# Token mixer of gated recurrence, forgetting attention and windowed pooling

A Trainium2 kernel in Tile, and a series of changes to it. Each change is traced through the code, then its result is given.

The kernel normalises and projects `x`, runs a gated recurrence and a pooling branch, then computes softmax attention with cumulative forget decay for 32 (group, head) pairs, each 512 queries by `4 * g + 4` key blocks. In the attention phase the main loop issues one `scores` call per step and, three steps later, the matching `values`. The generator `max_steps` runs ahead: per head it loads queries into slot `n % NQ` of `QMs`, `QQs` and `QBs`, takes row maxima by matmul and `V.tensor_reduce`, and places the negated maxima as two F16 parts in `QBs[i][64:66]`, which rows 64 and 65 of `KA` multiply by 256. The list `deadlines` sets at which step each `next(maxs)` happens, always before that step's `scores`. Semaphores follow the order in which the code writes the accesses, so this interleaving decides which data a `scores` call reads.

## The inputs

The reference program's inputs, by name, type and shape:

~~~text
x: float32 [1, 2048, 1024]
lower_bounds: float32 [1, 256]
pre_norm_g: float32 [1, 1024]
w_in: float32 [1, 1024, 3592]
hgrn_norm_g: float32 [1, 256]
fox_f_bias: float32 [1, 8]
pool_w: float32 [1, 4, 64, 64]
pool_scale: float32 [1, 256]
w_out: float32 [1, 1024, 1024]
post_norm_g: float32 [1, 1024]
~~~

## The kernel

This version passes the check below.

~~~python
import math
from contextlib import ExitStack
import concourse.bass as bass
import concourse.tile as tile
from concourse import mybir
from concourse.bass import ds, ts
from concourse.masks import make_identity
from concourse._compat import with_exitstack
F16 = mybir.dt.float16
BF16 = mybir.dt.bfloat16
F32 = mybir.dt.float32
I32 = mybir.dt.int32
I8 = mybir.dt.int8
AF = mybir.ActivationFunctionType
ALU = mybir.AluOpType
AX = mybir.AxisListType
PSUM = bass.MemoryType.PSUM
T = 2048
D = 1024
P = 128
NT = T // P
KC = D // P
GT = 512
NG = T // GT
EPS = 1e-6
TINY = 1e-30
SW = 256.0
SH = 16.0
INV = 1.0 / (SW * SH)
SM = 16.0
SV = 16.0
LEVELS = (64, 32, 16, 8, 4, 2)
WK = 2
NQ = 4
LEAD = 6
LAG = 3
GCPRE = 8
RATE = 0.67
POOL_LV = (64, 32, 16, 8, 4, 2)
LOGP = math.log(256.0)
NEG = -1e30
QA, FA, IA, GA, UB, GB, QC, KCOL, VC, GC, FC = (
    0, 256, 512, 768, 1024, 1280, 1536, 2048, 2560, 3072, 3584)
@with_exitstack
def kernel_body(
    ctx: ExitStack,
    tc: tile.TileContext,
    x, lower_bounds, pre_norm_g, w_in, hgrn_norm_g, fox_f_bias,
    pool_w, pool_scale, w_out, post_norm_g,
    out,
):
    nc = tc.nc
    V, S, G, PE = nc.vector, nc.scalar, nc.gpsimd, nc.tensor
    xf = x[0]
    outf = out[0]
    win = w_in[0]
    wout = w_out[0]
    cp = ctx.enter_context(tc.tile_pool(name="cp", bufs=1))
    spool = ctx.enter_context(tc.tile_pool(name="spool", bufs=3))
    S.preload_act_table_set("natural_log_exp_and_others")
    idf = cp.tile([P, P], F32, tag="idf", name="idf")
    make_identity(nc, idf)
    cneg = cp.tile([P, 8], F32, tag="cneg", name="cneg")
    G.memset(cneg, -0.5)
    g256 = cp.tile([P, KC], F32, tag="g256", name="g256")
    nc.scalar.dma_start(g256, pre_norm_g.rearrange("o (k p) -> p (o k)", p=P), allow_slow_non_contiguous=True)
    V.tensor_scalar(g256, g256, SW, None, op0=ALU.mult)
    fcs = cp.tile([P, NT, 8], F32, tag="fcs", name="fcs")
    chi = cp.tile([P, P], F16, tag="chi", name="chi")
    clo = cp.tile([P, P], F16, tag="clo", name="clo")
    biasg = cp.tile([P, NG, P], F32, tag="biasg", name="biasg")
    cref8 = cp.tile([P, NG, 8], F32, tag="cref8", name="cref8")
    qh_d = tc.dram_tile([4, P, T], F16, name="qh_d")
    ql_d = tc.dram_tile([4, P, T], F16, name="ql_d")
    kh_d = tc.dram_tile([4, P, T], F16, name="kh_d")
    kl_d = tc.dram_tile([4, P, T], F16, name="kl_d")
    na_d = tc.dram_tile([T, 256], F32, name="na_d")
    gc_d = tc.dram_tile([T, 512], F32, name="gc_d")
    c_d = tc.dram_tile([2, 8, T], F16, name="c_d")
    mh_d = tc.dram_tile([T, 6 * P], F16, name="mh_d")
    ml_d = tc.dram_tile([T, 6 * P], F16, name="ml_d")
    bh_d = tc.dram_tile([NT, P, 2, P], F16, name="bh_d")
    bl_d = tc.dram_tile([NT, P, 2, P], F16, name="bl_d")
    state = {"step": 0}
    phA = ExitStack()
    hpool = phA.enter_context(tc.tile_pool(name="hpool", bufs=1, reuse_waits="tile"))
    wpool = phA.enter_context(tc.tile_pool(name="wpool", bufs=3, reuse_waits="tile"))
    phP = ExitStack()
    psA = phP.enter_context(tc.tile_pool(name="psA", bufs=1, space=PSUM, reuse_waits="tile"))
    hTh = hpool.tile([P, KC, T], F16, tag="hTh", name="hTh")
    hTl = hpool.tile([P, KC, T], F16, tag="hTl", name="hTl")
    def pj(name):
        return psA.tile([P, 512], F32, tag="pj", name=name, bufs=2)
    def pm(name):
        return psA.tile([P, 512], F32, tag="pm", name=name, bufs=6)
    def load_w(segs, name, pool=None, hi_eng=None):
        n = sum(w for _, w in segs)
        pool = pool or wpool
        wh = pool.tile([P, KC, n], F16, tag="wh", name=f"wh_{name}")
        wl = pool.tile([P, KC, n], F16, tag="wl", name=f"wl_{name}")
        for q in range(KC // WK):
            st = wpool.tile([P, WK, n], F32, tag="wst", name=f"wst_{name}_{q}", bufs=3)
            o = 0
            for c0, w in segs:
                nc.sync.dma_start(st[:, :, o:o + w],
                                  win[q * WK * P:(q + 1) * WK * P, c0:c0 + w].rearrange("(k p) c -> p k c", p=P))
                o += w
            for kk in range(WK):
                k = q * WK + kk
                if hi_eng is None:
                    S.activation(wh[:, k, :], st[:, kk, :], AF.Copy, bias=0.0, scale=g256[:, k:k + 1])
                else:
                    hi_eng.tensor_scalar(wh[:, k, :], st[:, kk, :], g256[:, k:k + 1], 1.0, op0=ALU.mult, op1=ALU.mult)
                V.scalar_tensor_tensor(wl[:, k, :], st[:, kk, :], g256[:, k:k + 1], wh[:, k, :],
                                       op0=ALU.mult, op1=ALU.subtract)
        return wh, wl
    def proj_cm(ps, w, c0, g):
        wh, wl = w
        tok = ds(g * GT, GT)
        i = 0
        for a, b in ((wh, hTh), (wl, hTh), (wh, hTl)):
            for k in range(KC):
                PE.matmul(ps, a[:, k, c0:c0 + P], b[:, k, tok], start=i == 0, stop=i == 3 * KC - 1)
                i += 1
    def proj_tm(ps, w, c0, n, t):
        wh, wl = w
        tok = ds(t * P, P)
        i = 0
        for k in range(KC):
            for a, b in ((hTh, wh), (hTh, wl), (hTl, wh)):
                PE.matmul(ps, a[:, k, tok], b[:, k, c0:c0 + n], start=i == 0, stop=i == 3 * KC - 1)
                i += 1
    def x_load(xpool, t, tag="xt"):
        xt = (xpool if tag == "xt" else ap).tile([P, D], F32, tag=tag, name=f"xt{t}", bufs=1 if tag == "xt" else 2)
        nc.sync.dma_start(xt, xf[t * P:(t + 1) * P, :])
        ss = xpool.tile([P, 4], F32, tag="ss", name=f"ss{t}", bufs=2)
        xh = xpool.tile([P, D], F16, tag="xh", name=f"xh{t}", bufs=2)
        xl = xpool.tile([P, D], F16, tag="xl", name=f"xl{t}", bufs=2)
        S.activation(xh.bitcast(BF16), xt, AF.Square, bias=0.0, scale=1.0, accum_out=ss[:, 0:1])
        V.tensor_scalar(ss[:, 1:2], ss[:, 0:1], 1.0 / (D * SH * SH), EPS / (SH * SH),
                        op0=ALU.mult, op1=ALU.add)
        G.tensor_tensor(ss[:, 2:3], ss[:, 1:2], cneg[:, 0:1], op=ALU.pow)
        S.activation(xh, xt, AF.Copy, bias=0.0, scale=ss[:, 2:3])
        V.scalar_tensor_tensor(xl, xt, ss[:, 2:3], xh, op0=ALU.mult, op1=ALU.subtract)
        tok = ds(t * P, P)
        nc.sync.dma_start_transpose(hTh[:, :, tok], xh)
        nc.sync.dma_start_transpose(hTl[:, :, tok], xl)
    xs = ExitStack()
    ap = xs.enter_context(tc.tile_pool(name="apool", bufs=2, side="right", reuse_waits="tile"))
    def tok_i(t, wi, va):
        tt = t % 4
        pi = pj(f"pi{t}")
        proj_tm(pi[:, :264], wi, 0, 264, t)
        S.activation(va[:, tt, :], pi[:, :256], AF.Copy, bias=0.0, scale=INV)
        S.activation(fcs[:, t, :], pi[:, 256:264], AF.Copy, bias=0.0, scale=INV)
    def t512(tag, nm, bufs=2):
        return ap.tile([P, GT], F32, tag=tag, name=nm, bufs=bufs)
    def tmp(nm):
        return t512("tmp", nm, 4)
    def hgrn_f(g, ct, wf):
        u = f"_{g}_{ct}"
        pf = pj(f"pf{u}")
        proj_cm(pf, wf, ct * P, g)
        z, E = tmp(f"z{u}"), tmp(f"E{u}")
        S.activation(E, pf, AF.Abs, bias=0.0, scale=INV)
        S.activation(z, pf, AF.Copy, bias=0.0, scale=INV)
        S.activation(E, E, AF.Exp, bias=0.0, scale=-1.0)
        S.activation(E, E, AF.Ln, bias=1.0, scale=1.0)
        sg = tmp(f"sg{u}")
        V.scalar_tensor_tensor(sg, z, 0.0, E, op0=ALU.min, op1=ALU.subtract)
        G.tensor_tensor(z, sg, z, op=ALU.subtract)
        S.activation(z, z, AF.Exp, bias=0.0, scale=1.0)
        k = t512("k", f"k{u}")
        G.tensor_scalar(k, z, lbt[:, 4 + ct:5 + ct], 1.0, op0=ALU.mult, op1=ALU.mult)
        V.tensor_scalar(E, sg, -43.0, None, op0=ALU.max)
        S.activation(E, E, AF.Exp, bias=0.0, scale=-1.0)
        S.activation(E, E, AF.Ln, bias=lbt[:, 4 + ct:5 + ct], scale=lbt[:, 2 + ct:3 + ct])
        V.tensor_tensor(E, E, sg, op=ALU.add)
        V.tensor_scalar(E, E, lbt[:, 6 + ct:7 + ct], None, op0=ALU.max)
        b = t512("b", f"b{u}")
        V.tensor_tensor_scan(b, d0, E, initial=0.0, op0=ALU.mult, op1=ALU.add)
        lfo = sg
        G.tensor_tensor(lfo.rearrange("p (n two) -> p n two", two=2),
                        E.rearrange("p (n two) -> p n two", two=2),
                        odd.unsqueeze(1).to_broadcast([P, GT // 2, 2]), op=ALU.mult)
        q_d, k_d = t512("Qd", f"Qd{u}"), t512("Kd", f"Kd{u}")
        S.activation(k_d, lfo, AF.Exp, bias=0.0, scale=-1.0)
        S.activation(q_d, lfo, AF.Exp, bias=0.0, scale=1.0)
        G.tensor_tensor(k_d, k_d, k, op=ALU.mult)
        kk = t512("khat", f"khat{u}")
        bt = b.rearrange("p (n t) -> p n t", t=P)
        G.tensor_tensor(kk.rearrange("p (n t) -> p n t", t=P), bt[:, :, P - 1:P].to_broadcast([P, 4, P]), bt, op=ALU.subtract)
        S.activation(kk, kk, AF.Exp, bias=0.0, scale=1.0)
        G.tensor_tensor(kk, kk, k, op=ALU.mult)
        e = t512("qhat", f"qhat{u}")
        S.activation(e, b, AF.Exp, bias=0.0, scale=1.0)
        el = ap.tile([P, 4], F32, tag="el", name=f"el{u}", bufs=2)
        V.tensor_copy(el, e.rearrange("p (n t) -> p n t", t=P)[:, :, P - 1])
        return dict(k=k, b=b, qd=q_d, kd=k_d, kk=kk, qh=e, el=el)
    def hgrn_q(g, ct, wq, f):
        u = f"_{g}_{ct}"
        pq = pj(f"pq{u}")
        proj_cm(pq, wq, ct * P, g)
        th = tmp(f"th{u}")
        V.tensor_scalar(th, pq, INV, -80.0, op0=ALU.mult, op1=ALU.max)
        S.activation(th, th, AF.Exp, bias=0.0, scale=-1.0)
        V.tensor_scalar(th, th, 1.0, None, op0=ALU.add)
        V.reciprocal(th, th)
        qs = t512("qs", f"qs{u}")
        V.tensor_tensor(qs, th, pq, op=ALU.mult)
        G.tensor_tensor(f["qd"], f["qd"], qs, op=ALU.mult)
        G.tensor_tensor(f["qh"], f["qh"], qs, op=ALU.mult)
        f["qs"] = qs
    def hgrn_unit(g, ct, feats, va):
        f = feats.pop((g, ct))
        k, b, qs = f["k"], f["b"], f["qs"]
        u = f"_{g}_{ct}"
        at = ap.tile([P, 2, 4, P], F32, tag="at", name=f"at{u}", bufs=2)
        for hh in range(2):
            r = ds(64 * hh, 64)
            pd = pm(f"pd{u}_{hh}")
            for tt in range(4):
                tok = ds(tt * P, P)
                PE.matmul(pd[:, tok], f["kd"][r, tok], f["qd"][r, tok], start=tt == 0, stop=tt == 3, skip_group_check=True)
            V.tensor_tensor(at[:, hh], pd.rearrange("p (t s) -> p t s", t=4),
                            mdiag.unsqueeze(1).to_broadcast([P, 4, P]), op=ALU.mult)
        pk = pm(f"pk{u}")
        for tt in range(4):
            PE.transpose(pk[:, tt * P:(tt + 1) * P], f["kk"][:, tt * P:(tt + 1) * P], idf)
        khT = t512("khT", f"khT{u}", 1)
        S.activation(khT, pk, AF.Copy, bias=0.0, scale=1.0)
        yield "B"
        for li, h in enumerate(LEVELS):
            X = t512("X", f"X{u}_{h}", 4)
            Z = Zs[zc[0] % NZ]
            zc[0] += 1
            bv = b.rearrange("p (n two h) -> p n two h", two=2, h=h)
            Xv = X.rearrange("p (n two h) -> p n two h", two=2, h=h)
            n = GT // (2 * h)
            mid = bv[:, :, 0, h - 1:h].to_broadcast([P, n, h])
            E1 = G if h in POOL_LV else V
            E1.tensor_tensor(Xv[:, :, 1, :], bv[:, :, 1, :], mid, op=ALU.subtract)
            E1.tensor_tensor(Xv[:, :, 0, :], mid, bv[:, :, 0, :], op=ALU.subtract)
            S.activation(X, X, AF.Exp, bias=0.0, scale=1.0)
            qv = qs.rearrange("p (t n two h) -> p t n two h", t=4, two=2, h=h)
            kv = k.rearrange("p (n two h) -> p n two h", two=2, h=h)
            X5 = X.rearrange("p (t n two h) -> p t n two h", t=4, two=2, h=h)
            V.tensor_tensor(Xv[:, :, 0, :], Xv[:, :, 0, :], kv[:, :, 0, :], op=ALU.mult)
            for hh in range(2):
                r = slice(64 * hh, 64 * hh + 64)
                V.tensor_tensor(Z[r, :, hh, :].rearrange("p t (n h) -> p t n h", h=h), X5[r, :, :, 1, :], qv[r, :, :, 1, :], op=ALU.mult)
            pl = pm(f"pl{u}_{h}")
            plv = pl.rearrange("p (t u c) -> p t u c", t=4, u=2)
            for tt in range(4):
                PE.matmul(plv[:, tt].rearrange("p u c -> p (u c)"), X[:, tt * P:(tt + 1) * P], Z[:, tt].rearrange("p u c -> p (u c)"),
                          start=tt == 0, stop=tt == 3, skip_group_check=True)
            nb = 64 // h
            for hh in range(2):
                dst = at[:, hh].rearrange("p t (n two h) -> p t n two h", two=2, h=h)[:, :, :, 1, :]
                V.copy_predicated(dst, masks[h].rearrange("p (n h) -> p n h", h=h).unsqueeze(1).to_broadcast([P, 4, nb, h]),
                                  plv[:, :, hh].rearrange("p t (n h) -> p t n h", h=h))
            if li == 1:
                pu = pm(f"pu{u}")
                for tt in range(4):
                    PE.matmul(pu[:, tt * P:(tt + 1) * P], khT[:, tt * P:(tt + 1) * P], va[:, tt, ct * P:(ct + 1) * P],
                              start=tt == 0, stop=tt == 3, skip_group_check=True)
                olds = []
                for tt in range(4):
                    old = Sst[ct][Scur[ct] % NS]
                    Scur[ct] += 1
                    new = Sst[ct][Scur[ct] % NS]
                    olds.append(old)
                    for hh in range(2):
                        r = slice(64 * hh, 64 * hh + 64)
                        V.scalar_tensor_tensor(new[r, r], old[r, r], f["el"][r, tt:tt + 1],
                                               pu[r, tt * P + 64 * hh:tt * P + 64 * hh + 64], op0=ALU.mult, op1=ALU.add)
            if li == 3:
                po = pm(f"po{u}")
                for tt in range(4):
                    PE.matmul(po[:, tt * P:(tt + 1) * P], f["qh"][:, tt * P:(tt + 1) * P], olds[tt], start=tt == 0, stop=False,
                              skip_group_check=True)
            if li % 2 == 1:
                yield "L"
        for tt in range(4):
            for hh in range(2):
                c = 64 * hh
                PE.matmul(po[:, tt * P + c:tt * P + c + 64], at[:, hh, tt, :], va[:, tt, ct * P + c:ct * P + c + 64],
                          start=False, stop=(tt == 3 and hh == 1), skip_group_check=True)
        sq = tmp(f"sq{u}")
        S.activation(sq, po, AF.Square, bias=0.0, scale=1.0)
        rs = ap.tile([P, 16], F32, tag="rs", name=f"rs{u}", bufs=2)
        V.tensor_reduce(rs[:, 0:8], sq.rearrange("p (u v) -> p u v", v=64), op=ALU.add, axis=AX.X)
        V.tensor_scalar(rs[:, 0:8], rs[:, 0:8], 1.0 / 64, EPS / (INV * INV), op0=ALU.mult, op1=ALU.add)
        G.tensor_tensor(rs[:, 8:16], rs[:, 0:8], cneg, op=ALU.pow)
        ma = t512("ma", f"ma{u}", 1)
        V.tensor_tensor(ma.rearrange("p (u v) -> p u v", v=64), po.rearrange("p (u v) -> p u v", v=64),
                        rs[:, 8:16].unsqueeze(2).to_broadcast([P, 8, 64]), op=ALU.mult)
        nc.sync.dma_start(na_d[g * GT:(g + 1) * GT, ct * P:(ct + 1) * P].rearrange("(t p) c -> p t c", p=P),
                          ma.rearrange("p (t c) -> p t c", t=4))
        yield "D"
    def split(pool, src, scale, nm, n=GT):
        hi = pool.tile([P, GT], F16, tag="sph", name=f"{nm}h")[:, :n]
        lo = pool.tile([P, GT], F16, tag="spl", name=f"{nm}l")[:, :n]
        S.activation(hi, src, AF.Copy, bias=0.0, scale=scale)
        if scale == 1.0:
            V.tensor_tensor(lo, src, hi, op=ALU.subtract)
        else:
            V.scalar_tensor_tensor(lo, src, scale, hi, op0=ALU.mult, op1=ALU.subtract)
        return hi, lo
    def store_cm(src, ct, g):
        for v, dst in zip(split(spool, src, 1.0, f"mb{ct}_{g}_"), (bh_d, bl_d)):
            nc.sync.dma_start(dst[4 * g:4 * g + 4, :, ct, :].rearrange("t p c -> p t c"),
                              v.rearrange("p (t c) -> p t c", t=4))
    def store_tm(src, slot, g):
        for v, dst in zip(split(spool, src, 1.0, f"mx{slot}_{g}_"), (mh_d, ml_d)):
            nc.sync.dma_start(dst[g * GT:(g + 1) * GT, slot * P:(slot + 1) * P].rearrange("(t p) c -> p t c", p=P),
                              v.rearrange("p (t c) -> p t c", t=4))
    def kq_chunk(nm, half, c, g, w, hd, ld):
        ps = pj(f"p{nm}{half}{c}{g}")
        proj_cm(ps, w, c * P, g)
        hi, lo = split(spool, ps, INV, f"{nm}{half}{c}{g}")
        ct = 2 * half + c
        nc.sync.dma_start(hd[ct, :, g * GT:(g + 1) * GT], hi)
        nc.sync.dma_start(ld[ct, :, g * GT:(g + 1) * GT], lo)
    def kq_blocks():
        todo = [("k", KCOL, 1, kh_d, kl_d), ("q", QC, 0, qh_d, ql_d), ("q", QC, 1, qh_d, ql_d)]
        ws = [load_w([(todo[0][1] + 256, 256)], "k1")]
        yield
        for n, (nm, base, half, hd, ld) in enumerate(todo):
            if n + 1 < len(todo):
                nx = todo[n + 1]
                ws.append(load_w([(nx[1] + 256 * nx[2], 256)], f"{nx[0]}{nx[2]}"))
            else:
                ws.append(load_w([(GA, 256)], "ga"))
            for c in range(2):
                for g in range(NG):
                    kq_chunk(nm, half, c, g, ws[n], hd, ld)
                    yield
        state["wga"] = ws[-1]
    xstk = ExitStack()
    gwp = xstk.enter_context(tc.tile_pool(name="gwp", bufs=1, side="right", reuse_waits="tile"))
    xpool = xstk.enter_context(tc.tile_pool(name="xpool", bufs=2, side="right", reuse_waits="tile"))
    units = [(g, ct) for g in range(NG) for ct in range(2)]
    def new_tokens(g):
        return ap.tile([P, 4, 256], F32, tag="va", name=f"va{g}", bufs=2)
    toks = {0: new_tokens(0)}
    x_load(xpool, 0)
    wi = load_w([(IA, 256), (FC, 8)], "i", hi_eng=G)
    x_load(xpool, 1, "at")
    x_load(xpool, 2, "at")
    tok_i(0, wi, toks[0])
    x_load(xpool, 3)
    tok_i(1, wi, toks[0])
    wf = load_w([(FA, 256)], "f")
    tok_i(2, wi, toks[0])
    tok_i(3, wi, toks[0])
    lbt = ap.tile([P, 8], F32, tag="lbt", name="lbt", bufs=1)
    nc.sync.dma_start(lbt[:, 0:2], lower_bounds.rearrange("o (c p) -> p (o c)", p=P), allow_slow_non_contiguous=True)
    lb_e = ap.tile([P, 2], F32, tag="lb_e", name="lb_e", bufs=1)
    V.tensor_tensor(lb_e, lbt[:, 0:2], lbt[:, 0:2], op=ALU.subtract)
    S.activation(lb_e, lb_e, AF.Exp, bias=0.0, scale=1.0)
    lb_r = ap.tile([P, 2], F32, tag="lb_r", name="lb_r", bufs=1)
    V.reciprocal(lb_r, lb_e)
    V.tensor_tensor(lb_e, lb_e, lb_r, op=ALU.mult)
    V.tensor_tensor(lbt[:, 2:4], lb_e, lb_e, op=ALU.subtract)
    V.tensor_scalar(lbt[:, 4:6], lbt[:, 2:4], -1.0, 1.0, op0=ALU.mult, op1=ALU.add)
    V.tensor_scalar(lb_e, lbt[:, 2:4], 2.0 ** -50, None, op0=ALU.max)
    V.tensor_scalar(lb_r, lbt[:, 2:4], TINY, 2.0 ** -50, op0=ALU.max, op1=ALU.min)
    S.activation(lb_e, lb_e, AF.Ln, bias=0.0, scale=1.0)
    S.activation(lb_r, lb_r, AF.Ln, bias=0.0, scale=2.0 ** 50)
    V.tensor_tensor(lbt[:, 6:8], lb_e, lb_r, op=ALU.add)
    d0 = ap.tile([P, GT], F32, tag="d0", name="d0", bufs=1)
    G.memset(d0, 1.0)
    G.memset(d0.rearrange("p (n t) -> p n t", t=P)[:, :, 0:1], 0.0)
    odd = ap.tile([P, 2], F32, tag="odd", name="odd", bufs=1)
    G.memset(odd[:, 0:1], 0.0)
    G.memset(odd[:, 1:2], 1.0)
    masks = {}
    for h in LEVELS:
        m = ap.tile([P, 64], I8, tag=f"m{h}", name=f"m{h}", bufs=1)
        nb = 64 // h
        G.memset(m, 1)
        G.affine_select(out=m, in_=m, pattern=[[-2 * h, nb], [0, h]], compare_op=ALU.is_ge,
                        fill=0, base=0, channel_multiplier=1)
        G.affine_select(out=m, in_=m, pattern=[[2 * h, nb], [0, h]], compare_op=ALU.is_ge,
                        fill=0, base=h - 1, channel_multiplier=-1)
        masks[h] = m
    mdiag = ap.tile([P, P], F32, tag="mdiag", name="mdiag", bufs=1)
    G.memset(mdiag, 1.0)
    G.affine_select(out=mdiag, in_=mdiag, pattern=[[-2, 64], [0, 2]], compare_op=ALU.is_ge,
                    fill=0.0, base=0, channel_multiplier=1)
    G.affine_select(out=mdiag, in_=mdiag, pattern=[[1, P]], compare_op=ALU.is_ge,
                    fill=0.0, base=0, channel_multiplier=-1)
    wq = load_w([(QA, 256)], "q")
    feats = {units[0]: hgrn_f(0, 0, wf)}
    idh = cp.tile([P, P], F16, tag="idh", name="idh")
    V.tensor_copy(idh, idf)
    idb = cp.tile([P, P], BF16, tag="idb", name="idb")
    V.tensor_copy(idb, idf)
    negq = cp.tile([P, P], BF16, tag="negq", name="negq")
    G.memset(negq, 0.0)
    G.affine_select(out=negq, in_=negq, pattern=[[-1, P]], compare_op=ALU.is_ge,
                    fill=NEG, base=0, channel_multiplier=1)
    negk = cp.tile([P, P], BF16, tag="negk", name="negk")
    G.memset(negk, 0.0)
    G.affine_select(out=negk, in_=negk, pattern=[[1, P]], compare_op=ALU.is_ge,
                    fill=NEG, base=0, channel_multiplier=-1)
    NS = 5
    Sst, Scur = [], [0, 0]
    for ct in range(2):
        Sst.append([])
        for i in range(NS):
            s0 = ap.tile([P, P], F32, tag=f"S{ct}_{i}", name=f"S{ct}_{i}", bufs=1)
            V.memset(s0, 0.0)
            Sst[ct].append(s0)
    NZ = 3
    Zs = []
    for i in range(NZ):
        z = ap.tile([P, 4, 2, 64], F32, tag=f"Z{i}", name=f"Z{i}", bufs=1)
        G.memset(z, 0.0)
        Zs.append(z)
    zc = [0]
    x_load(xpool, 4)
    x_load(xpool, 5)
    hgrn_q(0, 0, wq, feats[units[0]])
    wk0 = load_w([(KCOL, 256)], "k0", pool=gwp)
    x_load(xpool, 6)
    x_load(xpool, 7)
    prev = None
    kq = None
    for n, (g, ct) in enumerate(units):
        nxt = units[n + 1] if n + 1 < len(units) else None
        def fill(j):
            if ct == 0 and g + 1 < NG:
                t = 4 * (g + 1) + j
                if j == 0:
                    toks[g + 1] = new_tokens(g + 1)
                tok_i(t, wi, toks[g + 1])
                if g + 2 < NG and j % 2:
                    x_load(xpool, 4 * (g + 2) + j // 2)
            elif ct == 1:
                if j % 2 == 0:
                    kq_chunk("k", 0, j // 2, g, wk0, kh_d, kl_d)
                elif g + 2 < NG:
                    x_load(xpool, 4 * (g + 2) + 2 + j // 2)
            else:
                next(kq)
        gen = hgrn_unit(g, ct, feats, toks[g])
        if n == 5:
            kq = kq_blocks()
            next(kq)
        if nxt:
            feats[nxt] = hgrn_f(nxt[0], nxt[1], wf)
        else:
            next(kq)
        if prev:
            next(prev)
        if nxt:
            hgrn_q(nxt[0], nxt[1], wq, feats[nxt])
        else:
            next(kq)
        next(gen)
        fill(0)
        fill(1)
        next(gen)
        fill(2)
        next(gen)
        fill(3)
        next(gen)
        prev = gen
    next(kq)
    next(kq)
    next(prev)
    xstk.close()
    xs.close()
    vp = ctx.enter_context(tc.tile_pool(name="vp", bufs=1, side="right", reuse_waits="tile"))
    Vt = vp.tile([P, NT, 8, 130], F16, tag="Vt", name="Vt")
    G.memset(Vt[:, :, :, 64:65], SV)
    K2, KA = [None] * NG, [None] * NG
    for c in range(2):
        K2[c] = vp.tile([P, 8, GT], F16, tag=f"K2_{c}", name=f"K2_{c}")
        KA[c] = vp.tile([P, 8, GT], F16, tag=f"KA_{c}", name=f"KA_{c}")
    QMs, QQs, QBs = [], [], []
    for i in range(NQ):
        qm = vp.tile([P, GT], F16, tag=f"QM{i}", name=f"QM{i}")
        G.memset(qm[64:68], 256.0)
        G.memset(qm[64:66], 0.0)
        qb = vp.tile([P, GT], F16, tag=f"QB{i}", name=f"QB{i}")
        G.memset(qb[64:68], 0.0)
        QMs.append(qm)
        QBs.append(qb)
        QQs.append(vp.tile([P, GT], F16, tag=f"QQ{i}", name=f"QQ{i}"))
    bs = ExitStack()
    fp = bs.enter_context(tc.tile_pool(name="fpool", bufs=1, side="right", reuse_waits="tile"))
    def fgates():
        fb = fp.tile([P, 8], F32, tag="fb", name="fb")
        nc.sync.dma_start(fb, fox_f_bias[0:1, :].to_broadcast([P, 8]))
        iot = fp.tile([P, P], I32, tag="iot", name="iot")
        G.iota(iot, pattern=[[1, P]], base=P, channel_multiplier=-1)
        V.tensor_scalar(iot, iot, 7, None, op0=ALU.bitwise_and)
        dlt = fp.tile([P, P], F32, tag="dlt", name="dlt")
        V.tensor_scalar(dlt, iot, 0, None, op0=ALU.is_equal)
        A0 = fp.tile([P, P], F32, tag="A0", name="A0")
        G.affine_select(out=A0, in_=dlt, pattern=[[1, P]], compare_op=ALU.is_ge, fill=0.0, base=-8, channel_multiplier=-1)
        V.tensor_tensor(fcs, fcs, fb.unsqueeze(1).to_broadcast([P, NT, 8]), op=ALU.add)
        fz = fcs.rearrange("p n h -> p (n h)")
        ea = fp.tile([P, P], F32, tag="ea", name="ea")
        S.activation(ea, fz, AF.Abs, bias=0.0, scale=1.0)
        S.activation(ea, ea, AF.Exp, bias=0.0, scale=-1.0)
        S.activation(ea, ea, AF.Ln, bias=1.0, scale=1.0)
        V.scalar_tensor_tensor(ea, fz, 0.0, ea, op0=ALU.min, op1=ALU.subtract)
        Bs, Ls = [], []
        for g in range(NG):
            Bg = fp.tile([P, P], F32, tag=f"B{g}", name=f"B{g}")
            G.affine_select(out=Bg, in_=dlt, pattern=[[0, P]], compare_op=ALU.is_ge, fill=0.0,
                            base=32 * g - 1, channel_multiplier=-1)
            Lg = fp.tile([P, P], F32, tag=f"L{g}", name=f"L{g}")
            V.tensor_tensor(Lg, A0, Bg, op=ALU.subtract)
            Bs.append(Bg)
            Ls.append(Lg)
        ones = fp.tile([P, P], F32, tag="ones", name="ones")
        G.memset(ones, 1.0)
        yield
        p1 = pm("fT")
        PE.transpose(p1[:, :P], ea, idf)
        lfT = fp.tile([P, P], F32, tag="lfT", name="lfT")
        V.tensor_copy(lfT, p1[:, :P])
        cw = fp.tile([P, P], F32, tag="cw", name="cw")
        V.tensor_tensor_scan(cw, ones, lfT, initial=0.0, op0=ALU.mult, op1=ALU.add)
        totb = fp.tile([P, P], F32, tag="totb", name="totb")
        V.tensor_scalar(totb, ones, cw[:, P - 1:P], None, op0=ALU.mult)
        yield
        pdl = pm("dl")
        pcr = pm("cr")
        for g in range(NG):
            PE.matmul(pdl[:, g:g + 1], Ls[g], totb[:, 0:1], start=g == 0, stop=g == NG - 1, skip_group_check=True)
            PE.matmul(pcr[:, 8 * g:8 * g + 8], totb, Bs[g][:, 0:8], start=g == 0, stop=g == NG - 1, skip_group_check=True)
        dl = fp.tile([P, NG], F32, tag="dl", name="dl")
        V.tensor_copy(dl, pdl[:, :NG])
        V.tensor_scalar(cref8.rearrange("p g h -> p (g h)"), pcr[:, :32], 8.0, None, op0=ALU.mult)
        crs = []
        for g in range(NG):
            cr = fp.tile([P, P], F32, tag=f"crel{g}", name=f"crel{g}")
            V.tensor_scalar(cr, cw, dl[:, g:g + 1], None, op0=ALU.add)
            crs.append(cr)
        c32 = fp.tile([P, P], F32, tag="c32", name="c32")
        V.tensor_scalar(c32, crs[0], -1.0 / 32, None, op0=ALU.mult)
        V.tensor_copy(chi, c32)
        V.tensor_tensor(clo, c32, chi, op=ALU.subtract)
        for i, src in enumerate((chi, clo)):
            nc.sync.dma_start(c_d[i].rearrange("h (t c) -> t h c", c=P), src)
        yield
        pb = pm("pbias")
        for g in range(NG):
            PE.transpose(pb[:, g * P:(g + 1) * P], crs[g], idf)
        V.tensor_scalar(biasg.rearrange("p g c -> p (g c)"), pb, -1.0, LOGP, op0=ALU.mult, op1=ALU.add)
        yield
    fg = fgates()
    i = 0
    for _ in kq:
        if i % 3 == 0:
            next(fg, None)
        i += 1
    for _ in fg:
        pass
    bs.close()
    bp = bs.enter_context(tc.tile_pool(name="bpool", bufs=2, side="right", reuse_waits="tile"))
    pscl = bp.tile([P, 2], F32, tag="pscl", name="pscl", bufs=1)
    nc.sync.dma_start(pscl, pool_scale.rearrange("o (c p) -> p (o c)", p=P), allow_slow_non_contiguous=True)
    V.tensor_scalar(pscl, pscl, SM * INV * 0.5, None, op0=ALU.mult)
    def kload(c):
        G.memset(KA[c][64:68], 256.0)
        tok = ds(c * GT, GT)
        nc.sync.dma_start(KA[c][66:68], c_d[:, :, tok])
        nc.sync.dma_start(KA[c][0:64], kh_d[:, :, tok].rearrange("c (e p) t -> p (c e) t", p=64))
        nc.sync.dma_start(K2[c][0:64], kh_d[:, :, tok].rearrange("c (e p) t -> p (c e) t", p=64))
        nc.sync.dma_start(K2[c][64:128], kl_d[:, :, tok].rearrange("c (e p) t -> p (c e) t", p=64))
    def v_block(half):
        w = load_w([(VC + 256 * half, 256)], f"v{half}") if half else wv0
        for t in range(NT):
            ps = pj(f"pv{half}_{t}")
            proj_tm(ps[:, :256], w, 0, 256, t)
            pv = ps[:, :256].rearrange("p (h d) -> p h d", d=64)
            vh = Vt[:, t, 4 * half:4 * half + 4, 0:64]
            S.activation(vh, pv, AF.Copy, bias=0.0, scale=INV * SV)
            V.scalar_tensor_tensor(Vt[:, t, 4 * half:4 * half + 4, 65:129], pv, INV * SV, vh, op0=ALU.mult, op1=ALU.subtract)
            yield
    def pool_block(wu, wgb):
        later = None
        for ct in range(2):
            pw = bp.tile([P, P], F32, tag="pw", name=f"pw{ct}", bufs=2)
            V.memset(pw, 0.0)
            for q in range(2):
                nc.sync.dma_start(pw[64 * q:64 * q + 64, 64 * q:64 * q + 64], pool_w[0, 2 * ct + q])
            wins = (2, 4) if ct == 0 else (8, 16)
            cor = bp.tile([P, 16], F32, tag="cor", name=f"cor{ct}", bufs=2)
            G.iota(cor, pattern=[[1, 16]], base=1, channel_multiplier=0, allow_small_or_imprecise_dtypes=True)
            invw = bp.tile([P, 1], F32, tag="invw", name=f"invw{ct}", bufs=2)
            for q in range(2):
                r = slice(64 * q, 64 * q + 64)
                V.tensor_scalar(cor[r], cor[r], float(wins[q]), 1.0 / wins[q], op0=ALU.min, op1=ALU.mult)
                V.memset(invw[r], 1.0 / wins[q])
            V.reciprocal(cor, cor)
            carry = None
            for g in range(NG):
                pu = pj(f"pu{ct}{g}")
                proj_cm(pu, wu, ct * P, g)
                ut = bp.tile([P, 16 + GT], F32, tag="ut", name=f"ut{ct}{g}", bufs=2)
                if g == 0:
                    V.memset(ut[:, 0:16], 0.0)
                else:
                    V.tensor_copy(ut[:, 0:16], carry[:, GT:GT + 16])
                S.activation(ut[:, 16:], pu, AF.Copy, bias=0.0, scale=INV)
                carry = ut
                cur, n = ut, 16 + GT
                accs = {}
                wd = 1
                while wd < wins[1]:
                    nx = bp.tile([P, 16 + GT], F32, tag=f"acc{wd.bit_length() % 2}", name=f"acc{ct}{g}_{wd}", bufs=1)
                    s0 = 2 * wd - 1
                    G.tensor_tensor(nx[:, s0:], cur[:, s0:], cur[:, s0 - wd:n - wd], op=ALU.add)
                    wd *= 2
                    accs[wd] = nx
                    cur = nx
                po = bp.tile([P, GT], F32, tag="po", name=f"po{ct}{g}", bufs=2)
                for q in range(2):
                    r = slice(64 * q, 64 * q + 64)
                    src = accs[wins[q]]
                    if g == 0:
                        V.tensor_tensor(src[r, 16:32], src[r, 16:32], cor[r], op=ALU.mult)
                    V.scalar_tensor_tensor(po[r], src[r, 16:], invw[r], ut[r, 16:], op0=ALU.mult, op1=ALU.subtract)
                pg = pj(f"pgb{ct}{g}")
                proj_cm(pg, wgb, ct * P, g)
                gt = bp.tile([P, GT], F32, tag="gtb", name=f"gtb{ct}{g}", bufs=2)
                S.activation(gt, pg, AF.Tanh, bias=0.0, scale=INV * 0.5)
                V.scalar_tensor_tensor(gt, gt, 1.0, pg, op0=ALU.add, op1=ALU.mult)
                if later:
                    later()
                def later(ct=ct, g=g, po=po, gt=gt, pw=pw):
                    pp = pm(f"pp{ct}{g}")
                    PE.matmul(pp, pw, po, start=True, stop=True)
                    mb = bp.tile([P, GT], F32, tag="mb", name=f"mb{ct}{g}", bufs=1)
                    V.scalar_tensor_tensor(mb, pp, pscl[:, ct:ct + 1], gt, op0=ALU.mult, op1=ALU.mult)
                    store_cm(mb, ct, g)
                yield
        yield
        later()
    wv0 = load_w([(VC, 256)], "v0")
    gnb = bp.tile([P, 256], F32, tag="gnb", name="gnb", bufs=1)
    nc.sync.dma_start(gnb, hgrn_norm_g[0:1, :].to_broadcast([P, 256]))
    V.tensor_scalar(gnb, gnb, SM * INV * 0.5, None, op0=ALU.mult)
    for t in range(NT):
        rows = slice(t * P, (t + 1) * P)
        na = bp.tile([P, 256], F32, tag="na", name=f"na{t}", bufs=2)
        nc.sync.dma_start(na, na_d[rows, :])
        pg = pj(f"pga{t}")
        proj_tm(pg[:, :256], state["wga"], 0, 256, t)
        ga = bp.tile([P, 256], F32, tag="ga", name=f"ga{t}", bufs=1)
        S.activation(ga, pg[:, :256], AF.Tanh, bias=0.0, scale=INV * 0.5)
        V.scalar_tensor_tensor(ga, ga, 1.0, pg[:, :256], op0=ALU.add, op1=ALU.mult)
        G.tensor_tensor(na, na, gnb, op=ALU.mult)
        V.tensor_tensor(na, na, ga, op=ALU.mult)
        for v, dst in zip(split(spool, na, 1.0, f"mxa{t}_", 256), (mh_d, ml_d)):
            nc.sync.dma_start(dst[rows, 0:256], v[:, 0:256])
    for half in range(2):
        for _ in v_block(half):
            pass
    kload(0)
    kload(1)
    wu = load_w([(UB, 256)], "u")
    wgb = load_w([(GB, 256)], "gb")
    for _ in pool_block(wu, wgb):
        pass
    wgc = [load_w([(GC + 256 * half, 256)], f"gc{half}") for half in range(2)]
    bs.close()
    phP.close()
    wk = ctx.enter_context(tc.tile_pool(name="wk", bufs=2, side="right", reuse_waits="tile"))
    psB = ctx.enter_context(tc.tile_pool(name="psB", bufs=1, space=PSUM, reuse_waits="tile"))
    def bank(tag, name, bufs=2):
        return psB.tile([P, 512], F32, tag=tag, name=name, bufs=bufs)
    def gc_steps():
        for t in range(NT):
            for half in range(2):
                ps = bank("ty", f"pgc{half}_{t}")
                proj_tm(ps[:, :256], wgc[half], 0, 256, t)
                gt = spool.tile([P, 256], F32, tag="gtc", name=f"gtc{half}_{t}", bufs=2)
                S.activation(gt, ps[:, :256], AF.Tanh, bias=0.0, scale=INV * 0.5)
                V.scalar_tensor_tensor(gt, gt, 1.0, ps[:, :256], op0=ALU.add, op1=ALU.mult)
                nc.sync.dma_start(gc_d[t * P:(t + 1) * P, 256 * half:256 * half + 256], gt)
                yield
    lz = {}
    def open_late():
        phA.close()
        kp = ctx.enter_context(tc.tile_pool(name="kp", bufs=1, reuse_waits="tile"))
        for c in range(2, NG):
            K2[c] = kp.tile([P, 8, GT], F16, tag=f"K2_{c}", name=f"K2_{c}")
            KA[c] = kp.tile([P, 8, GT], F16, tag=f"KA_{c}", name=f"KA_{c}")
        lz["kp"] = kp
        lz["woh"] = kp.tile([P, KC, D], F16, tag="woh", name="woh")
        lz["wol"] = kp.tile([P, KC, D], F16, tag="wol", name="wol")
        lz["gpo"] = kp.tile([P, D], F32, tag="gpo", name="gpo")
    def late_loads():
        kp, woh, wol = lz["kp"], lz["woh"], lz["wol"]
        kload(2)
        for k in range(KC):
            st = kp.tile([P, D], F32, tag="xr", name=f"wo{k}", bufs=2)
            kr = (0, 1, 4, 5, 6, 7, 2, 3)[k]
            nc.sync.dma_start(st, wout[kr * P:(kr + 1) * P, :])
            S.activation(woh[:, k, :], st, AF.Copy, bias=0.0, scale=SW)
            V.scalar_tensor_tensor(wol[:, k, :], st, SW, woh[:, k, :], op0=ALU.mult, op1=ALU.subtract)
            yield
        nc.sync.dma_start(lz["gpo"], post_norm_g[0:1, :].to_broadcast([P, D]))
        kload(3)
        yield
    order = [(g, h) for g in range(NG) for h in range(8)]
    def max_steps():
        for n, (g, h) in enumerate(order):
            i = n % NQ
            r = slice(64 * (h % 2), 64 * (h % 2) + 64)
            tok = ds(g * GT, GT)
            nc.sync.dma_start(QMs[i][0:64], qh_d[h // 2, r, tok])
            nc.sync.dma_start(QQs[i][0:64], qh_d[h // 2, r, tok])
            nc.sync.dma_start(QQs[i][64:128], qh_d[h // 2, r, tok])
            nc.sync.dma_start(QBs[i][0:64], ql_d[h // 2, r, tok])
            M = wk.tile([P, 4, 4], F32, tag="M", name=f"M{g}_{h}", bufs=2) if g else None
            Mf = wk.tile([P, 4], F32, tag="Mf", name=f"Mf{g}_{h}", bufs=2)
            for qi in range(4):
                for c in range(g + 1):
                    last = c == g
                    w = (qi + 1) * P if last else GT
                    mx = bank("mx", f"mx{g}_{h}_{qi}_{c}")
                    PE.matmul(mx[:, :w], QMs[i][:68, qi * P:(qi + 1) * P], KA[c][:68, h, :w], start=True, stop=not last)
                    if last:
                        PE.matmul(mx[:, w - P:w], idb, negq, start=False, stop=True)
                    dst = M[:, qi, c:c + 1] if g else Mf[:, qi:qi + 1]
                    V.tensor_reduce(dst, mx[:, :w], op=ALU.max, axis=AX.X)
                    yield n
            if g > 0:
                V.tensor_reduce(Mf, M[:, :, :g + 1], op=ALU.max, axis=AX.X)
            V.tensor_scalar(Mf, Mf, cref8[:, g, h:h + 1], -1.0 / 256, op0=ALU.add, op1=ALU.mult)
            Mc = wk.tile([P, 4, 2], F16, tag="Mc", name=f"Mc{g}_{h}", bufs=2)
            V.tensor_copy(Mc[:, :, 0], Mf)
            V.tensor_tensor(Mc[:, :, 1], Mf, Mc[:, :, 0], op=ALU.subtract)
            yield n
            pt = bank("ty", f"mt{g}_{h}")
            for qi in range(4):
                PE.matmul(pt[64:66, qi * P:(qi + 1) * P], Mc[:, qi, :], idh, start=qi == 0, stop=qi == 3, skip_group_check=True)
            S.activation(QBs[i][64:66], pt[64:66], AF.Copy, bias=0.0, scale=1.0)
            yield n + 1
    def scores(n, g, h, j):
        i = n % NQ
        q0 = max(0, j - 4 * g)
        off = q0 * P
        diag = j >= 4 * g
        c, jj = j // 4, j % 4
        st = bank("st", f"st{g}_{h}_{j}")
        PE.matmul(st[:, off:], K2[c][:, h, jj * P:(jj + 1) * P], QQs[i][:, off:], start=True, stop=False)
        PE.matmul(st[:, off:], KA[c][:68, h, jj * P:(jj + 1) * P], QBs[i][:68, off:], start=False, stop=not diag)
        if diag:
            PE.matmul(st[:, off:off + P], idb, negk, start=False, stop=True)
        pf = wk.tile([P, GT], F32, tag="pf", name=f"pf{g}_{h}_{j}", bufs=3)
        ph = wk.tile([P, GT], F16, tag="ph", name=f"ph{g}_{h}_{j}", bufs=5)
        pl = wk.tile([P, GT], F16, tag="pl", name=f"pl{g}_{h}_{j}", bufs=4)
        bias = biasg[:, g, 8 * j + h:8 * j + h + 1]
        k = state["step"] % 4
        state["step"] += 1
        S.activation(pf[:, off:], st[:, off:], AF.Exp, bias=bias, scale=0.125)
        if k % 2 == 0:
            G.tensor_scalar(ph[:, off:], pf[:, off:], 1.0, 1.0, op0=ALU.mult, op1=ALU.mult)
        else:
            S.activation(ph[:, off:], st[:, off:], AF.Exp, bias=bias, scale=0.125)
        (G if k == 1 else V).tensor_tensor(pl[:, off:], pf[:, off:], ph[:, off:], op=ALU.subtract)
        return ph, pl, q0
    def values(n, g, h, j, ph, pl, q0):
        if j == 0:
            state[n] = bank("o", f"o{g}_{h}")
        po = state[n]
        pov = po[:, :260].rearrange("p (q d) -> p q d", d=65)
        for qi in range(q0, 4):
            qs = slice(qi * P, (qi + 1) * P)
            PE.matmul(pov[:, qi, :], ph[:, qs], Vt[:, j, h, 0:65], start=(j == 0 and qi == 0), stop=False, skip_group_check=True)
            PE.matmul(pov[:, qi, 0:64], ph[:, qs], Vt[:, j, h, 65:129], start=False, stop=False, skip_group_check=True)
            PE.matmul(pov[:, qi, :], pl[:, qs], Vt[:, j, h, 0:65], start=False, stop=(j == 4 * g + qi), skip_group_check=True)
        if j < 4 * g + 3:
            return
        if h % 2 == 0:
            state["oc"] = wk.tile([P, 4, P], F32, tag="oc", name=f"oc{g}_{h}", bufs=2)
            state["gt"] = wk.tile([P, 4, P], F32, tag="gt", name=f"gtl{g}_{h}", bufs=1)
            nc.sync.dma_start(state["gt"], gc_d[g * GT:(g + 1) * GT, (h // 2) * P:(h // 2 + 1) * P].rearrange("(q p) c -> p q c", p=P))
        oc, gt = state["oc"], state["gt"]
        rl = wk.tile([P, 4], F32, tag="rl", name=f"rl{g}_{h}", bufs=2)
        V.reciprocal(rl, pov[:, :, 64])
        V.tensor_scalar(rl, rl, SM * INV * 0.5, None, op0=ALU.mult)
        cs = slice(64 * (h % 2), 64 * (h % 2) + 64)
        V.tensor_tensor(oc[:, :, cs], pov[:, :, 0:64], rl.unsqueeze(2).to_broadcast([P, 4, 64]), op=ALU.mult)
        del state[n]
        if h % 2 == 1:
            G.tensor_tensor(oc, oc, gt, op=ALU.mult)
            store_tm(oc.rearrange("p q c -> p (q c)"), 2 + h // 2, g)
    def out_tile(t, tags):
        kp, woh, wol, gpo = lz["kp"], lz["woh"], lz["wol"], lz["gpo"]
        mh = kp.tile([P, KC, P], F16, tag="mh", name=f"mh{t}", bufs=2)
        ml = kp.tile([P, KC, P], F16, tag="ml", name=f"ml{t}", bufs=2)
        for m, src, srcb in ((mh, mh_d, bh_d), (ml, ml_d, bl_d)):
            nc.sync.dma_start_transpose(m[:, 0:6, :], src[t * P:(t + 1) * P, :])
            nc.sync.dma_start(m[:, 6:8, :], srcb[t])
        ss = kp.tile([P, 4], F32, tag="oss", name=f"oss{t}", bufs=2)
        xr = kp.tile([P, D], F32, tag="xr", name=f"xr{t}", bufs=2)
        nc.sync.dma_start(xr, xf[t * P:(t + 1) * P, :])
        yt = kp.tile([P, D], F32, tag="yt", name=f"yt{t}", bufs=2)
        yield
        for q in range(2):
            py = bank(tags[q], f"y{t}_{q}")
            i = 0
            cs = slice(512 * q, 512 * q + 512)
            for k in range(KC):
                for a, b in ((mh, woh), (mh, wol), (ml, woh)):
                    PE.matmul(py, a[:, k, :], b[:, k, cs], start=i == 0, stop=i == 3 * KC - 1)
                    i += 1
                if k < KC - 1:
                    yield
            junk = kp.tile([P, GT], BF16, tag="junk", name=f"ojunk{t}_{q}", bufs=1)
            S.activation(junk, py, AF.Square, bias=0.0, scale=1.0, accum_out=ss[:, q:q + 1])
            V.tensor_tensor(yt[:, cs], py, gpo[:, cs], op=ALU.mult)
            yield
        V.tensor_tensor(ss[:, 2:3], ss[:, 0:1], ss[:, 1:2], op=ALU.add)
        V.tensor_scalar(ss[:, 2:3], ss[:, 2:3], 1.0 / D, EPS * (SM * SW) ** 2, op0=ALU.mult, op1=ALU.add)
        G.tensor_tensor(ss[:, 3:4], ss[:, 2:3], cneg[:, 0:1], op=ALU.pow)
        V.scalar_tensor_tensor(yt, yt, ss[:, 3:4], xr, op0=ALU.mult, op1=ALU.add)
        nc.sync.dma_start(outf[t * P:(t + 1) * P, :], yt)
    def out_steps():
        for t in range(NT):
            tail = t >= NT - 4
            tags = (("ty", "ty"), ("st", "st"), ("mx", "mx"), ("o", "o"))[t % 4] if tail else ("ty", "ty")
            while t // 4 >= state["done"]:
                yield False
            for _ in out_tile(t, tags):
                yield True
    state["done"] = 0
    maxs = max_steps()
    outs = out_steps()
    loads = iter(())
    gcs = gc_steps()
    pend = []
    durs = [4 * g + 4 for g, h in order]
    starts = [sum(durs[:n]) for n in range(len(order))]
    deadlines = []
    for n in range(len(order)):
        d0_ = durs[max(n - 1, 0)]
        y = durs[n] + 2
        for k in range(y):
            deadlines.append(starts[n] - d0_ - LEAD + (k + 1) * d0_ / y)
    credit = 0.0
    def pop_value():
        a = pend.pop(0)
        values(*a)
        n, g, h, j = a[:4]
        if h == 7 and j == 4 * g + 3:
            state["closing"] = (state["step"] + 10, g)
    for _ in range(GCPRE):
        next(gcs)
    step = 0
    for n, (g, h) in enumerate(order):
        for j in range(4 * g + 4):
            while deadlines and deadlines[0] <= step:
                deadlines.pop(0)
                next(maxs)
            pend.append((n, g, h, j) + scores(n, g, h, j))
            if gcs is not None:
                if next(gcs, 0) == 0:
                    gcs = None
                    open_late()
                    loads = late_loads()
            elif step % 2 == 0:
                next(loads, None)
            if "closing" in state and state["step"] >= state["closing"][0]:
                state["done"] = state.pop("closing")[1] + 1
            credit += RATE
            while credit >= 1.0:
                credit -= 1.0
                if not next(outs, False):
                    credit = 0.0
            if len(pend) > LAG:
                pop_value()
            step += 1
    while pend:
        pop_value()
    state["done"] = NG
    for _ in outs:
        pass
_INS = ['x', 'lower_bounds', 'pre_norm_g', 'w_in', 'hgrn_norm_g', 'fox_f_bias', 'pool_w', 'pool_scale', 'w_out', 'post_norm_g']
_OUTS = [((1, 2048, 1024), 'float32')]
def kernel(**inputs):
    import numpy as _np
    import concourse.bacc as _bacc
    import concourse.tile as _tile
    from concourse import mybir as _mybir
    from concourse.bass_utils import run_bass_kernel_spmd as _run
    nc = _bacc.Bacc("TRN2", target_bir_lowering=False, num_devices=1)
    arrays, args = {}, []
    for name in _INS:
        a = _np.ascontiguousarray(inputs[name])
        arrays[f"in_{name}_dram"] = a
        args.append(nc.dram_tensor(f"in_{name}_dram", a.shape, _mybir.dt.from_np(a.dtype), kind="ExternalInput").ap())
    for i, (shape, dtype) in enumerate(_OUTS):
        dt = _mybir.dt.from_np(_np.dtype(dtype))
        args.append(nc.dram_tensor(f"out_{i}_dram", shape, dt, kind="ExternalOutput").ap())
    with _tile.TileContext(nc) as tc:
        kernel_body(tc, *args)
    r = _run(nc, [arrays], core_ids=[0])
    got = tuple(r.results[0][f"out_{i}_dram"] for i in range(len(_OUTS)))
    return got[0]
~~~

## The check

Each version is built for the chip and then run in the instruction-level simulator with its race detector on. The run must end, and the outputs must be finite and agree with the reference within bounds. A version can fail by a data race (a PSUM bank conflict among them), a semaphore race, a deadlock, NaN or inf, wrong values, a read of memory that it has not written, or a refusal by the build. The simulator fills memory that was never written with NaN and refuses most reads of bytes that still belong to an earlier tile. Tile gives a tile its slot at its first write; tiles of one tag take their slots in the order in which the code first writes them, while other ready work may be reordered; a deadlock over slots is found when the kernel is built.

## Change 1, to the kernel above

~~~diff
--- before.py
+++ after.py
@@ -33,6 +33,7 @@
 WK = 2
 NQ = 4
 LEAD = 6
+MTL = 2
 LAG = 3
 GCPRE = 8
 RATE = 0.67
@@ -724,6 +725,7 @@
             nc.sync.dma_start(QBs[i][0:64], ql_d[h // 2, r, tok])
             M = wk.tile([P, 4, 4], F32, tag="M", name=f"M{g}_{h}", bufs=2) if g else None
             Mf = wk.tile([P, 4], F32, tag="Mf", name=f"Mf{g}_{h}", bufs=2)
+            left = MTL if n else 0
             for qi in range(4):
                 for c in range(g + 1):
                     last = c == g
@@ -734,6 +736,9 @@
                         PE.matmul(mx[:, w - P:w], idb, negq, start=False, stop=True)
                     dst = M[:, qi, c:c + 1] if g else Mf[:, qi:qi + 1]
                     V.tensor_reduce(dst, mx[:, :w], op=ALU.max, axis=AX.X)
+                    left -= 1
+                    if left == 0:
+                        mt()
                     yield n
             if g > 0:
                 V.tensor_reduce(Mf, M[:, :, :g + 1], op=ALU.max, axis=AX.X)
@@ -742,11 +747,15 @@
             V.tensor_copy(Mc[:, :, 0], Mf)
             V.tensor_tensor(Mc[:, :, 1], Mf, Mc[:, :, 0], op=ALU.subtract)
             yield n
-            pt = bank("ty", f"mt{g}_{h}")
-            for qi in range(4):
-                PE.matmul(pt[64:66, qi * P:(qi + 1) * P], Mc[:, qi, :], idh, start=qi == 0, stop=qi == 3, skip_group_check=True)
-            S.activation(QBs[i][64:66], pt[64:66], AF.Copy, bias=0.0, scale=1.0)
-            yield n + 1
+            def mt(g=g, h=h, i=i, Mc=Mc):
+                pt = bank("ty", f"mt{g}_{h}")
+                for qi in range(4):
+                    PE.matmul(pt[64:66, qi * P:(qi + 1) * P], Mc[:, qi, :], idh, start=qi == 0, stop=qi == 3,
+                              skip_group_check=True)
+                S.activation(QBs[i][64:66], pt[64:66], AF.Copy, bias=0.0, scale=1.0)
+        for _ in range(MTL):
+            yield n
+        mt()
     def scores(n, g, h, j):
         i = n % NQ
         q0 = max(0, j - 4 * g)
@@ -847,7 +856,7 @@
     deadlines = []
     for n in range(len(order)):
         d0_ = durs[max(n - 1, 0)]
-        y = durs[n] + 2
+        y = durs[n] + 1 + (MTL if n == len(order) - 1 else 0)
         for k in range(y):
             deadlines.append(starts[n] - d0_ - LEAD + (k + 1) * d0_ / y)
     credit = 0.0
@@ -864,7 +873,7 @@
         for j in range(4 * g + 4):
             while deadlines and deadlines[0] <= step:
                 deadlines.pop(0)
-                next(maxs)
+                next(maxs, None)
             pend.append((n, g, h, j) + scores(n, g, h, j))
             if gcs is not None:
                 if next(gcs, 0) == 0:
~~~

The change moves the `pt` matmuls and the copy into `QBs[i][64:66]` into a closure `mt`, called two max reductions into the next head or after the generator's closing yields, and resizes `deadlines`. Two things are to be checked: whether each head's `mt` writes `QBs[i][64:66]` before `scores` reads it, and whether `deadlines` holds enough entries for `maxs` to reach the closing `mt()`.

In `max_steps`, head n's `mt` is called after the second `V.tensor_reduce` of head n + 1, on that head's second `next`. Its deadline is `starts[n]` - 6 + 2·`durs[n]`/y with y at least `durs[n + 1] + 1`, so below `starts[n]` - 4. The `while` loop runs before that step's `scores`, and heads 0 to 30 have their rows in time.

Head 31 has 16 yields in its reductions, one after `Mc` and two closing ones, and `mt()` needs one further `next`: the twentieth. `y` is 16 + 1 + 2 = 19. The generator stays suspended at the second closing `yield n`, and no other line advances it.

`QBs[3][64:66]` keeps the maxima of head 27 (g = 3, h = 3). `scores` for g = 3, h = 7 subtracts those, so `LOGP` no longer bounds its exponent. From j = 12 the keys lie inside group 3, where `biasg` exceeds `LOGP` and rises with position. There `pf` passes 65504, and `G.tensor_scalar` writes inf into the F16 `ph`.

Verdict: it produces NaN or inf.

Result: the version produced NaN or inf.

~~~text
NonfiniteError: ph3_7_12_16107 has 29266 nonfinite elements, 44.6563720703125%
~~~

## Change 2, to the kernel above

~~~diff
--- before.py
+++ after.py
@@ -33,6 +33,7 @@
 WK = 2
 NQ = 4
 LEAD = 6
+MTL = 2
 LAG = 3
 GCPRE = 8
 RATE = 0.67
@@ -724,6 +725,7 @@
             nc.sync.dma_start(QBs[i][0:64], ql_d[h // 2, r, tok])
             M = wk.tile([P, 4, 4], F32, tag="M", name=f"M{g}_{h}", bufs=2) if g else None
             Mf = wk.tile([P, 4], F32, tag="Mf", name=f"Mf{g}_{h}", bufs=2)
+            left = MTL if n else 0
             for qi in range(4):
                 for c in range(g + 1):
                     last = c == g
@@ -734,6 +736,9 @@
                         PE.matmul(mx[:, w - P:w], idb, negq, start=False, stop=True)
                     dst = M[:, qi, c:c + 1] if g else Mf[:, qi:qi + 1]
                     V.tensor_reduce(dst, mx[:, :w], op=ALU.max, axis=AX.X)
+                    left -= 1
+                    if left == 0:
+                        mt()
                     yield n
             if g > 0:
                 V.tensor_reduce(Mf, M[:, :, :g + 1], op=ALU.max, axis=AX.X)
@@ -742,11 +747,15 @@
             V.tensor_copy(Mc[:, :, 0], Mf)
             V.tensor_tensor(Mc[:, :, 1], Mf, Mc[:, :, 0], op=ALU.subtract)
             yield n
-            pt = bank("ty", f"mt{g}_{h}")
-            for qi in range(4):
-                PE.matmul(pt[64:66, qi * P:(qi + 1) * P], Mc[:, qi, :], idh, start=qi == 0, stop=qi == 3, skip_group_check=True)
-            S.activation(QBs[i][64:66], pt[64:66], AF.Copy, bias=0.0, scale=1.0)
-            yield n + 1
+            def mt(g=g, h=h, i=i, Mc=Mc):
+                pt = bank("ty", f"mt{g}_{h}")
+                for qi in range(4):
+                    PE.matmul(pt[64:66, qi * P:(qi + 1) * P], Mc[:, qi, :], idh, start=qi == 0, stop=qi == 3,
+                              skip_group_check=True)
+                S.activation(QBs[i][64:66], pt[64:66], AF.Copy, bias=0.0, scale=1.0)
+        for _ in range(MTL):
+            yield n
+        mt()
     def scores(n, g, h, j):
         i = n % NQ
         q0 = max(0, j - 4 * g)
@@ -847,7 +856,7 @@
     deadlines = []
     for n in range(len(order)):
         d0_ = durs[max(n - 1, 0)]
-        y = durs[n] + 2
+        y = durs[n] + 1 + (MTL + 1 if n == len(order) - 1 else 0)
         for k in range(y):
             deadlines.append(starts[n] - d0_ - LEAD + (k + 1) * d0_ / y)
     credit = 0.0
@@ -864,7 +873,7 @@
         for j in range(4 * g + 4):
             while deadlines and deadlines[0] <= step:
                 deadlines.pop(0)
-                next(maxs)
+                next(maxs, None)
             pend.append((n, g, h, j) + scores(n, g, h, j))
             if gcs is not None:
                 if next(gcs, 0) == 0:
~~~

The change defers each head's `pt` matmuls and copy into `QBs[i][64:66]` to a closure `mt`, run during the next head or at the generator's end, and gives the last head `MTL + 1` additional deadlines. Two things are to be checked: whether the entries of `deadlines` carry `maxs` through the closing `mt()`, and whether `Mc` and `QBs[i]` still belong to the deferred head when `mt` runs.

`max_steps` yields `durs[n] + 1` times per head: 4(g + 1) reductions and the `yield n` after `Mc`. Heads 0 to 30 get exactly that many entries. Head 31 needs 17 for its own yields, 2 for the closing ones and 1 to run `mt()`; `y` is 16 + 1 + 3 = 20. Its last entry is 304 - 6 = 298, ahead of its first `scores` at step 304, and `next(maxs, None)` absorbs the generator's end. For n < 31, `mt` runs on head n + 1's second entry, below `starts[n]` - 4.

`mt` binds `i` and `Mc` as defaults. Tag `Mc` has two slots, and head n + 1 creates its own `Mc` only after at least four reductions, so head n's tile is intact at the second. For head 0, `left` starts at 0 and only falls, so no unbound `mt` is called. Head n + 4 reloads `QBs[i]` after `starts[n + 3]` - 6, which is at least `starts[n + 1]` + 2; head n's `scores` are all issued by then. `mt` itself runs after `starts[n]` - 6, while head n - 4's last `scores` comes before `starts[n - 3]`, which is at most `starts[n]` - 12.

Verdict: it passes the check.

Result: the version passed the check.

## Change 3, on top of change 2

~~~diff
--- before.py
+++ after.py
@@ -856,7 +856,7 @@
     deadlines = []
     for n in range(len(order)):
         d0_ = durs[max(n - 1, 0)]
-        y = durs[n] + 1 + (MTL + 1 if n == len(order) - 1 else 0)
+        y = durs[n] + 2
         for k in range(y):
             deadlines.append(starts[n] - d0_ - LEAD + (k + 1) * d0_ / y)
     credit = 0.0
~~~

The change sets the number of deadlines per head to `durs[n] + 2` for every head, while `max_steps` keeps its deferred `mt`. Two things are to be checked: whether each head's `mt` writes `QBs[i][64:66]` before that head's `scores` reads it, and whether the loads into `QQs[i]` and `QBs[i]` are issued only after the last `scores` of the head four earlier.

Every head now has `durs[n] + 2` entries, while `max_steps` uses `durs[n] + 1`. Head n's `mt` runs n - 1 entries (29 for head 31) before head n's last entry, which stands at `starts[n] - LEAD`; for head 0 it is head 1's first entry, at -5.33. Each `mt` precedes its head's `scores`.

The generator gains one `next` per head. In group 0, head N's loads run on `next` number 5N + 1, and entry e stands at 2e/3 - 10. Head 6 loads on entry 31, at 10.67, hence at step 11, into slot 6 % 4 = 2. Head 2 owns steps 8 to 11, and the `while` loop precedes that step's `scores`.

Dependencies follow the written order, so there is no race: head 2's `scores` at j = 3 waits for the loads and multiplies its own keys by head 6's queries in `QQs[2]` and `QBs[2][0:64]`. Head 7's loads, entry 36 at step 14, do the same to head 3 at j = 2 and 3. Tokens 384 to 511 in head 2 and 256 to 511 in head 3 get wrong attention weights.

Verdict: it gives wrong values.

Result: the version gave wrong values.

~~~text
output 0 (1, 2048, 1024): relative error 5.010e-02 (under 2e-2 is asked for); farthest at (0, 466, 752): -2.6965112686157227 for -1.0351535081863403
~~~

## Change 4, to the kernel above

This one passes the check and is taken as given; a later change starts from it.

~~~diff
--- before.py
+++ after.py
@@ -864,7 +864,7 @@
         for j in range(4 * g + 4):
             while deadlines and deadlines[0] <= step:
                 deadlines.pop(0)
-                next(maxs)
+                next(maxs, None)
             pend.append((n, g, h, j) + scores(n, g, h, j))
             if gcs is not None:
                 if next(gcs, 0) == 0:
~~~

## Change 5, on top of change 4

~~~diff
--- before.py
+++ after.py
@@ -33,6 +33,7 @@
 WK = 2
 NQ = 4
 LEAD = 6
+MTL = 2
 LAG = 3
 GCPRE = 8
 RATE = 0.67
@@ -724,6 +725,7 @@
             nc.sync.dma_start(QBs[i][0:64], ql_d[h // 2, r, tok])
             M = wk.tile([P, 4, 4], F32, tag="M", name=f"M{g}_{h}", bufs=2) if g else None
             Mf = wk.tile([P, 4], F32, tag="Mf", name=f"Mf{g}_{h}", bufs=2)
+            left = MTL if n else 0
             for qi in range(4):
                 for c in range(g + 1):
                     last = c == g
@@ -847,7 +849,7 @@
     deadlines = []
     for n in range(len(order)):
         d0_ = durs[max(n - 1, 0)]
-        y = durs[n] + 2
+        y = durs[n] + 1 + (MTL + 1 if n == len(order) - 1 else 0)
         for k in range(y):
             deadlines.append(starts[n] - d0_ - LEAD + (k + 1) * d0_ / y)
     credit = 0.0
~~~

The change adds the constant `MTL` and a local `left` in `max_steps`, and sets the deadlines per head to `durs[n] + 1`, with `MTL + 1` more for the last head. Two things are to be checked: whether each head's `QQs[i]` and `QBs[i]` are filled before its `scores` reads them, and whether `deadlines` has enough entries for `max_steps` to finish its last head.

`max_steps` still yields `durs[n] + 2` times per head and writes `QBs[i][64:66]` before the last yield, while `deadlines` holds `durs[n] + 1` entries for each head before the last. One entry is lost with each of them. Loads stay in time here, head 11's at step 53 against 56. The maxima of heads 8, 9, 10 and 11 are written at steps 34, 43, 52 and 61, with `scores` starting at 32, 40, 48 and 56.

Their first 2, 3, 4 and 5 key blocks thus use the rows of the head four earlier. In group 1, queries of `qi` 0 meet only j = 0 to 4. Heads 8 to 10 get wrong weights but keep j = 4 under their own maxima. Head 11 (g = 1, h = 3) subtracts head 7's maxima in all five blocks. Where those lie far above a row's own, `ph` and `pl` round to zero, `pov[:, 0, 64]` is zero, and `V.reciprocal(rl, pov[:, :, 64])` yields inf.

`deadlines` has 355 entries for 384 needed, so head 31 is never loaded; that concerns steps from 304 on, long after head 11.

Verdict: it produces NaN or inf.

Result: the version produced NaN or inf.

~~~text
NonfiniteError: rl1_3_9083 has 39 nonfinite elements, 7.6171875%
~~~

## Change 6, on top of change 2

~~~diff
--- before.py
+++ after.py
@@ -736,9 +736,6 @@
                         PE.matmul(mx[:, w - P:w], idb, negq, start=False, stop=True)
                     dst = M[:, qi, c:c + 1] if g else Mf[:, qi:qi + 1]
                     V.tensor_reduce(dst, mx[:, :w], op=ALU.max, axis=AX.X)
-                    left -= 1
-                    if left == 0:
-                        mt()
                     yield n
             if g > 0:
                 V.tensor_reduce(Mf, M[:, :, :g + 1], op=ALU.max, axis=AX.X)
~~~

The change removes the countdown of `left` and the `mt()` call from the reduction loop of `max_steps`, keeping the definition of `mt` and the call after the closing yields. Two things are to be checked: whether `QBs[i][64:66]` holds the current head's `Mc` values when `scores` reads it, and whether the exponentials written to `ph` stay within the range of `F16`.

`G.memset(qb[64:68], 0.0)` clears rows 64 to 67 of every `QBs[i]`; the loads write only `QBs[i][0:64]`, and the `S.activation` inside `mt` is the one later writer of rows 64 and 65. The remaining `mt()` stands after the closing yields and runs once, bound to head 31 with `i` = 3. At step 0, `scores` of head 0 reads zeros in `QBs[0][64:66]`, and the 256 in `KA` multiplies them to zero: no maximum is subtracted.

The exponent is then q·k/8 + `biasg`, with `biasg` = `LOGP` - `crs[0]`. `crs[0]` is a running sum of log-sigmoid values, all negative, so the bias rises with every key. With the row maximum subtracted the exponent stays, up to rounding, at or below `LOGP` and `pf` at or below 256. Without it, any score plus decay above about 5.55 puts `pf` past 65504.

Key block j = 0 already accumulates 128 decays. At this step `k` is 0, so `G.tensor_scalar` copies `pf` into the F16 `ph` of head g = 0, h = 0, and those elements become inf.

Verdict: it produces NaN or inf.

Result: the version produced NaN or inf.

~~~text
NonfiniteError: ph0_0_0_6576 has 16200 nonfinite elements, 24.71923828125%
~~~
